# PEER first-quarter gate scatter moved to the two-bank form, ahead-panel low splits moved from VectorE to GpSimd, first adaLN row load issued earlier

A Trainium2 kernel in raw Bass, reviewed for correctness before it was run.

## The reference

~~~python
import jax, jax.numpy as jnp
from jax import lax
import numpy as np
D_MODEL = 1024
BATCH = 1
SEQ = 256
DEPTH = 2
N_MIXERS = 2
CONV_WIDTH = 3
MLA_HEADS = 8
Q_LORA = 384
KV_LORA = 256
QK_NOPE = 128
QK_ROPE = 64
QK_HEAD = QK_NOPE + QK_ROPE
V_HEAD = 128
ROPE_THETA = 10000.0
ATTN_BLOCK = 128
PEER_HEADS = 8
PEER_KEYS = 128
PEER_EXPERTS = PEER_KEYS * PEER_KEYS
PEER_DKEY = 256
PEER_HALF = PEER_DKEY // 2
PEER_TOPK = 16
PEER_CHUNK = 128
NORM_EPS = 1e-6
kernel_name = "hybrid_shortconv_mla_peer_adaln"
def rms_norm(x, g):
    xf = x.astype(jnp.float32)
    y = xf * lax.rsqrt(jnp.mean(xf * xf, axis=-1, keepdims=True) + NORM_EPS)
    return (y * g.astype(jnp.float32)).astype(x.dtype)
def modulate(x, g, shift, scale):
    return rms_norm(x, g) * (1 + scale[:, None, :]) + shift[:, None, :]
def short_conv_mixer(h, w_in, w_conv, w_out):
    b_gate, c_gate, v = jnp.split(h @ w_in, 3, axis=-1)
    u = c_gate * v
    conv = lax.conv_general_dilated(
        u, w_conv[:, None, :].astype(u.dtype), window_strides=(1,),
        padding=[(CONV_WIDTH - 1, 0)], dimension_numbers=("NWC", "WIO", "NWC"),
        feature_group_count=D_MODEL)
    return (b_gate * conv) @ w_out
def apply_rope(x, cos, sin):
    half = x.shape[-1] // 2
    x1, x2 = x[..., :half], x[..., half:]
    return jnp.concatenate([x1 * cos - x2 * sin, x1 * sin + x2 * cos], axis=-1)
def mla_mixer(h, positions, w_in, q_a_g, kv_a_g, w_qb, w_kvb, q_g, k_g, w_out):
    B, S, _ = h.shape
    q_lat, kv_lat, k_rope = jnp.split(h @ w_in, [Q_LORA, Q_LORA + KV_LORA], axis=-1)
    q = (rms_norm(q_lat, q_a_g) @ w_qb).reshape(B, S, MLA_HEADS, QK_HEAD)
    kv = (rms_norm(kv_lat, kv_a_g) @ w_kvb).reshape(B, S, MLA_HEADS, QK_NOPE + V_HEAD)
    k_nope, v = kv[..., :QK_NOPE], kv[..., QK_NOPE:]
    k = jnp.concatenate(
        [k_nope, jnp.broadcast_to(k_rope[:, :, None, :], (B, S, MLA_HEADS, QK_ROPE))], axis=-1)
    q = rms_norm(q, q_g)
    k = rms_norm(k, k_g)
    inv_freq = ROPE_THETA ** (-jnp.arange(0, QK_ROPE, 2, dtype=jnp.float32) / QK_ROPE)
    ang = positions[..., None].astype(jnp.float32) * inv_freq
    cos = jnp.cos(ang)[:, :, None, :].astype(h.dtype)
    sin = jnp.sin(ang)[:, :, None, :].astype(h.dtype)
    q = jnp.concatenate([q[..., :QK_NOPE], apply_rope(q[..., QK_NOPE:], cos, sin)], axis=-1)
    k = jnp.concatenate([k[..., :QK_NOPE], apply_rope(k[..., QK_NOPE:], cos, sin)], axis=-1)
    scale = QK_HEAD ** -0.5
    outs = []
    for start in range(0, S, ATTN_BLOCK):
        end = start + ATTN_BLOCK
        s = jnp.einsum("bqhd,bkhd->bhqk", q[:, start:end], k[:, :end]).astype(jnp.float32) * scale
        mask = (start + jnp.arange(ATTN_BLOCK))[:, None] >= jnp.arange(end)[None, :]
        p = jax.nn.softmax(jnp.where(mask, s, -jnp.inf), axis=-1).astype(v.dtype)
        outs.append(jnp.einsum("bhqk,bkhd->bqhd", p, v[:, :end]))
    o = jnp.concatenate(outs, axis=1).reshape(B, S, MLA_HEADS * V_HEAD)
    return o @ w_out
def peer_mixer(h, w_q, subkeys, u_tab, v_tab):
    B, S, D = h.shape
    tokens = h.reshape(-1, PEER_CHUNK, D)
    def chunk_fn(xc):
        C = xc.shape[0]
        q = (xc @ w_q).reshape(C, PEER_HEADS, 2, PEER_HALF)
        s = jnp.einsum("chpd,hpnd->chpn", q, subkeys).astype(jnp.float32)
        top_s, top_i = lax.top_k(s, PEER_TOPK)
        cand = top_s[:, :, 0, :, None] + top_s[:, :, 1, None, :]
        best_s, best_pos = lax.top_k(cand.reshape(C, PEER_HEADS, PEER_TOPK * PEER_TOPK), PEER_TOPK)
        ia = jnp.take_along_axis(top_i[:, :, 0], best_pos // PEER_TOPK, axis=-1)
        ib = jnp.take_along_axis(top_i[:, :, 1], best_pos % PEER_TOPK, axis=-1)
        expert = ia * PEER_KEYS + ib
        g = jax.nn.softmax(best_s, axis=-1).astype(xc.dtype)
        act = jax.nn.gelu(jnp.einsum("chkd,cd->chk", u_tab[expert], xc), approximate=False) * g
        return jnp.einsum("chk,chkd->cd", act, v_tab[expert])
    return lax.map(chunk_fn, tokens).reshape(B, S, D)
def setup_inputs(seed: int = 0) -> dict:
    key = jax.random.key(seed)
    ks = jax.random.split(key, 24)
    f32 = jnp.float32
    n_conv = (DEPTH + N_MIXERS - 1) // N_MIXERS
    n_mla = DEPTH // N_MIXERS
    D = D_MODEL
    def nrm(k, shape, std):
        return jax.random.normal(k, shape, f32) * std
    def gain(k, shape):
        return 1.0 + 0.02 * jax.random.normal(k, shape, f32)
    x = jax.random.normal(ks[0], (BATCH, SEQ, D), f32)
    c = jax.random.normal(ks[1], (BATCH, D), f32)
    positions = jnp.broadcast_to(jnp.arange(SEQ, dtype=jnp.int32)[None, :], (BATCH, SEQ))
    return {
        "x": x,
        "c": c,
        "positions": positions,
        "tok_norm": gain(ks[2], (DEPTH, D)),
        "ch_norm": gain(ks[3], (DEPTH, D)),
        "ada_w": nrm(ks[4], (DEPTH, D, 6 * D), 0.5 * D ** -0.5),
        "ada_b": nrm(ks[5], (DEPTH, 6 * D), 0.02),
        "conv_in_w": nrm(ks[6], (n_conv, D, 3 * D), D ** -0.5),
        "conv_w": nrm(ks[7], (n_conv, CONV_WIDTH, D), CONV_WIDTH ** -0.5),
        "conv_out_w": nrm(ks[8], (n_conv, D, D), D ** -0.5),
        "mla_in_w": nrm(ks[9], (n_mla, D, Q_LORA + KV_LORA + QK_ROPE), D ** -0.5),
        "q_a_norm": gain(ks[10], (n_mla, Q_LORA)),
        "kv_a_norm": gain(ks[11], (n_mla, KV_LORA)),
        "q_b_w": nrm(ks[12], (n_mla, Q_LORA, MLA_HEADS * QK_HEAD), Q_LORA ** -0.5),
        "kv_b_w": nrm(ks[13], (n_mla, KV_LORA, MLA_HEADS * (QK_NOPE + V_HEAD)), KV_LORA ** -0.5),
        "q_norm": gain(ks[14], (n_mla, QK_HEAD)),
        "k_norm": gain(ks[15], (n_mla, QK_HEAD)),
        "mla_out_w": nrm(ks[16], (n_mla, MLA_HEADS * V_HEAD, D), (MLA_HEADS * V_HEAD) ** -0.5),
        "peer_q_w": nrm(ks[17], (DEPTH, D, PEER_HEADS * PEER_DKEY), D ** -0.5),
        "peer_subkeys": nrm(ks[18], (DEPTH, PEER_HEADS, 2, PEER_KEYS, PEER_HALF), PEER_HALF ** -0.5),
        "peer_u": nrm(ks[19], (DEPTH, PEER_EXPERTS, D), D ** -0.5),
        "peer_v": nrm(ks[20], (DEPTH, PEER_EXPERTS, D), 0.5),
    }
def reference(x, c, positions, tok_norm, ch_norm, ada_w, ada_b, conv_in_w, conv_w, conv_out_w,
              mla_in_w, q_a_norm, kv_a_norm, q_b_w, kv_b_w, q_norm, k_norm, mla_out_w,
              peer_q_w, peer_subkeys, peer_u, peer_v):
    c_act = jax.nn.silu(c)
    for i in range(DEPTH):
        mod = c_act @ ada_w[i] + ada_b[i]
        sh1, sc1, g1, sh2, sc2, g2 = jnp.split(mod, 6, axis=-1)
        h = modulate(x, tok_norm[i], sh1, sc1)
        j = i // N_MIXERS
        if i % N_MIXERS == 0:
            y = short_conv_mixer(h, conv_in_w[j], conv_w[j], conv_out_w[j])
        else:
            y = mla_mixer(h, positions, mla_in_w[j], q_a_norm[j], kv_a_norm[j], q_b_w[j],
                          kv_b_w[j], q_norm[j], k_norm[j], mla_out_w[j])
        x = x + g1[:, None, :] * y
        h = modulate(x, ch_norm[i], sh2, sc2)
        x = x + g2[:, None, :] * peer_mixer(h, peer_q_w[i], peer_subkeys[i], peer_u[i], peer_v[i])
    return x
_drawn_inputs = setup_inputs
def setup_inputs(seed=0):
    import zlib
    import numpy as np
    out = dict(_drawn_inputs(seed))
    spreads = {}
    factors = {'tok_norm': 3.017,
     'ch_norm': 19.67,
     'q_a_norm': 8.0,
     'kv_a_norm': 8.0,
     'q_norm': 8.0,
     'k_norm': 8.0}
    for name, (base, spread) in spreads.items():
        noise = np.random.default_rng([zlib.crc32(name.encode()), seed]).standard_normal(out[name].shape)
        drawn = base * np.exp(spread * noise) if base else spread * noise
        out[name] = __import__('jax').numpy.asarray(drawn.astype(out[name].dtype))
    for name, factor in factors.items():
        out[name] = (out[name] * factor).astype(out[name].dtype)
    return out
~~~

## The kernel before

This version passed the check below.

Parts that the change does not touch are left out, as marked.

~~~python
from contextlib import ExitStack
import numpy as np
import concourse.bass as bass
from concourse import mybir
F32 = mybir.dt.float32
F32R = mybir.dt.float32r
BF16 = mybir.dt.bfloat16
F16 = mybir.dt.float16
U32 = mybir.dt.uint32
I32 = mybir.dt.int32
ALU = mybir.AluOpType
ACT = mybir.ActivationFunctionType
AX = mybir.AxisListType
P = 128
D = 1024
KB = D // P
T = 256
TT = T // P
HEADS = 8
Q_LORA, KV_LORA, ROPE, NOPE, VH = 384, 256, 64, 128, 128
HALF_ROPE = ROPE // 2
QB, KVB = Q_LORA // P, KV_LORA // P
KEYS, TOPK = 128, 16
PAIRS = 2 * HEADS
SEL = HEADS * TOPK
EPS = 1e-6
QK_HEAD = NOPE + ROPE
RAW = 4
HI, LO = 4, 2
HI_LEAD = HI - 1
ADA = 6
ADA_FIRST = 40
QUART = KEYS // 4
AHEAD = QUART
GT = 16
DUP = 4
AFTER = (1, 2, 3, 5, 6, 7)
SEARCH = [p for h in range(HEADS) for p in [("q", 2 * h), ("q", 2 * h + 1)] + ([("u", AFTER.index(h))] if h in AFTER else [])]
EARLY = len(AFTER)
POOL_AHEAD = 6
EXP_AFTER = 5
TURN = (11, 13)
SCATTER = 13
FIRST = KEYS // 8
def groups_after(j):
    n = AHEAD - EARLY - SCATTER
    return range((j - SCATTER) * FIRST // n, (j - SCATTER + 1) * FIRST // n)
QUAD = 4
CANDS = 64
CAND_ROWS = ((0, 0, 1, 16), (16, 1, 3, 8), (40, 4, 4, 4), (56, 8, 8, 1))
G_SCALE = 2.0 ** 14
NEG = -3.0e38
C_ID, C_ONE, C_MASK = 0, 128, 256
C_HEAD = 640
C_GROUP = C_HEAD + 15
C_FIRST = C_GROUP + 12
C_SPREAD = C_FIRST + 8
C_FREQ = C_SPREAD + 2 * P
C_N = C_FREQ + 1
V_TOK, V_CH, V_ADAB, V_CONV, V_QA, V_KVA, V_QN, V_KN = 0, 16, 32, 128, 152, 155, 157, 160
V_N = 164
STAGES = [("conv_in", 24), ("conv_out", 8), ("sel0", 22), ("ahead0", 26), ("mix0", 192), ("last0", 32),
# ... lines 63 to 73 left out
WIDTHS = {BASE["q_b"] + _j: 2 * Q_LORA for _j in range(6)} | {BASE["k_b"] + _j: 2 * KV_LORA for _j in range(4)}
MLA_ORDER = (3, 4, 5, 6, 0, 1, 2)
PAIRS_IN_ORDER = ("conv_in", "conv_out", "sel0", "mla_in", "mla_out", "sel1")
QB_ORDER = (4, 5, 0, 1, 2, 3)
TWO_PI = 2.0 * np.pi
# ... lines 79 to 82 left out
ROUND = 12582912.0
def program(nc, xT_in, c_in, pos_in, vec_in, con_in, ada_in, pan_in, key_in, iota_in, u_in, v_in, out):
    ctx = ExitStack()
    with ctx:
        def sb(name, shape, dt=F32):
            return ctx.enter_context(nc.sbuf_tensor(name, shape, dt))
        def sem(name):
            return ctx.enter_context(nc.semaphore(name))
# ... lines 91 to 182 left out
        banks = lambda b, n: ctx.enter_context(nc.psum_tensor(f"bank{b}", [P, n * 512], F32))
# ... lines 184 to 186 left out
        PAN = ps[0:2]
        STAT = ps[2]
        SC = ps[3:5]
        TR = ps[5:7]
        OV = ps[7]
        YB = ps[2:6]
        GB = ps[6:8]
        BC = (SC[0], SC[1], STAT, SC[0], SC[1])
        angle_a, angle_b = OV[:, 0:T], OV[:, T:2 * T]
        q_lat = [ps[5][:, 0:T], ps[6][:, 0:T], ps[5][:, T:2 * T]]
        VB = [ps[b] for b in (3, 4, 7, 1)]
        QN = [ps[b] for b in (0, 1, 5, 0)]
# ... lines 199 to 305 left out
        block = ctx.enter_context(nc.Block())
        def ring(stage, j, unroll=0, it=0):
            i = BASE[stage] + j
            step = unroll // RAW * 16
            return i % RAW, i % LO, it * step + 16 * (i // RAW + 1), it * unroll + (i + 1)
        @block.sync
        def _(sp):
            def load(src, index, stage, j, unroll=0, it=0, width=D):
                slot, _, _, n = ring(stage, j, unroll, it)
                sp.wait_ge(lo_done, n)
                sp.dma_start(raw[:, slot, 0:width], src[bass.ds(index, 1), :, 0:width].rearrange("o p n -> p (o n)")
                             ).then_inc(landed[slot], 16)
# ... lines 318 to 323 left out
            def load_experts(l):
# ... lines 325 to 338 left out
                for first in (0, 4):
# ... lines 340 to 342 left out
                    if l == 0 and first == 0:
                        sp.wait_ge(g_done, 2 + 64)
                        sp.dma_start(posi, pos_in.partition_broadcast(P)).then_inc(s_pos, 16)
            sp.dma_start(crow[:], c_in.partition_broadcast(P)).then_inc(s_c, 16)
# ... lines 347 to 391 left out
        def _(pe):
# ... lines 393 to 424 left out
            def first_pair(hi, lo, count, wait, acts=norm_act, fill=0):
                slots = []
                for half in range(2):
                    if half:
                        busy(STAT, fill)
                    pair_hi(hi, count, slots, acts, half * KB // 2, (half + 1) * KB // 2, wait if half == 0 else None)
                pair_lo(lo, count, slots, acts)
            def conv_pair():
# ... lines 433 to 435 left out
                first, second = range(KB // 2), range(KB // 2, KB)
                pe.wait_ge(lo_done, ring("conv_out", 0)[3] + RAW)
                pe.wait_ge(evac["conv_in"], 2 + 23)
                for k in first:
# ... lines 440 to 442 left out
                    block(0, k, w_hi, 1)
                pe.wait_ge(hi_done, ring("conv_out", 1)[3])
                pe.wait_ge(evac["conv_in"], 2 + 24)
                for k in first:
# ... lines 447 to 452 left out
                mm.then_inc(pair_lo_used, 1)
                pe.wait_ge(lo_done, ring("conv_out", 1)[3] + RAW)
                for k in second:
                    block(1, k, w_hi, 0)
# ... lines 457 to 493 left out
            def wait_split(stage, j, unroll, it):
                slot, lo_slot, _, n = ring(stage, j, unroll, it)
                pe.wait_ge(lo_done, n + RAW)
                return slot, lo_slot
            def wait_u(l, stage, j, unroll, it, nth):
# ... lines 499 to 501 left out
            def hi_then_lo(bank, stage, j, acts):
                hi_slot, lo_slot, _, n = ring(stage, j)
                pe.wait_ge(hi_done, n)
                for k in range(KB):
                    w = slice(k * P, (k + 1) * P)
                    pe.matmul(bank, w_hi[:, hi_slot, w], acts[0][k], start=(k == 0), stop=False)
                    pe.matmul(bank, w_hi[:, hi_slot, w], acts[1][k], start=False, stop=False)
                pe.wait_ge(lo_done, n + RAW)
                for k in range(KB):
                    w = slice(k * P, (k + 1) * P)
# ... lines 512 to 516 left out
            def wide_u_panel(l, stage, j, unroll, it, nth, bank):
                hi_slot, lo_slot, _, n = ring(stage, j, unroll, it)
                pe.wait_ge(hi_done, n)
                pe.wait_ge(pan_read[l], 2 + AHEAD + 16)
                pe.wait_ge(u_summed, nth)
                for k in range(KB):
                    w, a = slice(k * P, (k + 1) * P), slice(k * T, (k + 1) * T)
                    pe.matmul(bank[:, 0:2 * T], w_hi[:, hi_slot, w], act_two[:, :, a], start=(k == 0), stop=False,
                              skip_group_check=True)
                pe.wait_ge(lo_done, n + RAW)
                for k in range(KB):
                    w, a = slice(k * P, (k + 1) * P), slice(k * T, (k + 1) * T)
                    mm = pe.matmul(bank[:, 0:T], w_lo[:, lo_slot, w], act_hi[:, a], start=False, stop=(k == KB - 1),
                                   skip_group_check=True)
                mm.then_inc(pan_done, 1)
            def v_products(slots, par, e, t, halves=range(2)):
                a = slice(e * T + t * P, e * T + (t + 1) * P)
                for wt, parts in ((wt_hi, (0, 1)), (wt_lo, (0,))):
# ... lines 535 to 538 left out
                return mm
            def v_panel(stage, j, unroll, it, par, e):
                slots = wait_split(stage, j, unroll, it)
                for t in range(TT):
                    mm = v_products(slots, par, e, t)
                mm.then_inc(pan_done, 1)
            def scatter_side(l, par, count):
                pe.wait_ge(hot_ready, count)
                pe.wait_ge(g_read, count + 1)
                hb = hot_b[:, par, :].rearrange("p (t b) -> p t b", t=GT)
                hg = hot_g[:, par, :].rearrange("p (t a) -> p t a", t=GT)
                for t in range(GT):
                    o = t % (GT // 2) * 2 * QUART
                    mm = pe.matmul(GB[t // (GT // 2)][:, o:o + 2 * QUART], hb[:, t, :], hg[:, t, :], start=True,
                                   stop=True)
                mm.then_inc(g_done, 1)
            def scatter(l, par, count):
                pe.wait_ge(hot_ready, count)
                pe.wait_ge(g_read, count)
                hb = hot_b[:, par, :].rearrange("p (t b) -> p t b", t=GT)
                hg = hot_g[:, par, :].rearrange("p (t x a) -> p t x a", x=2, t=GT)
                for t in range(GT):
                    for x in range(2):
                        mm = pe.matmul(GB[par][:, t * QUART:(t + 1) * QUART], hb[:, t, :], hg[:, t, x, :],
                                       start=(x == 0), stop=(x == 1))
                mm.then_inc(g_done, 1)
            def peer(l):
                busy(SC[0], 4)
                block_square_sum(2 * l + 2)
                busy(SC[0], 2)
                spread_rstd(2 * l + 2)
                busy(SC[0], 4)
                pe.wait_ge(s_key, 16 * (l + 1))
                def scores(i, h, p):
                    pe.wait_ge(pan_read[l], i + 3)
# ... lines 574 to 585 left out
                def turn(t):
                    pe.wait_ge(dec_done, TT * l + t + 1)
                    for x in range(2):
                        chosen = eq[t].rearrange("p (n j) -> p n j", j=TOPK)[:, x * SEL:(x + 1) * SEL]
                        for j in range(TOPK):
                            pe.matmul(GB[t][:, x * P:(x + 1) * P], chosen[:, :, j], ident_b[:],
                                      start=(j == 0), stop=(j == TOPK - 1))
                    mm = pe.transpose(GB[t][:, 2 * P:3 * P], gate[:, t, :], ident)
                    mm.then_inc(idx_done, 1)
                for j in range(AHEAD - EARLY):
                    if j in TURN:
                        turn(TURN.index(j))
                    u_panel(l, f"ahead{l}", j, len(SEARCH) + 1 + j, PAN[j % 2])
                    for g in groups_after(j) if j >= SCATTER else ():
                        if g == 1:
                            pe.wait_ge(idx_copied, TT * (l + 1))
                        scatter(l, g % 2, 64 * l + g + 1)
                for n in range(4):
                    pe.matmul(YB[n][:], zero[:], act_hi[:, 0:512], start=True, stop=False, skip_group_check=True)
                for q in range(3):
                    with pe.Fori(0, 8) as it:
                        for s in range(2):
                            j = 64 * q + 4 * s
                            wide_u_panel(l, f"mix{l}", j, 8, it, it * 4 + (96 * l + 32 * q + 2 * s + 1), PAN[0])
                            pe.wait_ge(wt_ready, it * 2 + (64 * l + 16 * q + s + 1))
                            v_panel(f"mix{l}", j + 1, 8, it, s, 0)
# ... lines 612 to 659 left out
            def attention():
# ... lines 661 to 682 left out
                for k in range(KVB):
                    pe.wait_ge(lo_done, ring("v_b", k)[3] + RAW)
                    for n, bank in enumerate(VB):
                        a = slice(n // 2 * P, n // 2 * P + P)
# ... lines 687 to 818 left out
        def _(act):
            def split_hi(stage, j, unroll=0, it=0):
# ... lines 821 to 823 left out
                act.wait_ge(pan_done, n)
                nc.scalar.copy(w_hi[:, slot, 0:width], raw[:, slot, 0:width]).then_inc(hi_done, 1)
            def split_act(n, c0, width):
                act.wait_ge(f32_ready, n)
                nc.scalar.copy(act_hi[:, c0:c0 + width], lat[:, c0:c0 + width]).then_inc(act_hi_ready, 1)
            def warm(func):
                nc.scalar.activation(warm_to[:], eps[:], func)
# ... lines 831 to 845 left out
            def conv_high(k):
                act.wait_ge(conv_gated, k + 1 if k < KB // 2 else KB)
                if k >= KB // 2 + 2:
                    act.wait_ge(conv_split, k - 1)
                nc.scalar.copy(conv_act[0][k], conv_ps[k]).then_inc(conv_hi, 1)
            def residual_panels(stage, after):
                warm(ACT.Sqrt)
# ... lines 853 to 857 left out
            def gelu(l, stage, j, unroll, it, bank, slot):
                act.wait_ge(pan_done, ring(stage, j, unroll, it)[3] + HI)
                nc.scalar.activation(ring_g[:, bass.ds(slot * T, T)], bank[:, 0:T], ACT.Gelu).then_inc(pan_read[l], 1)
            def copy_low(l, stage, j, unroll, it, bank, slot):
                act.wait_ge(pan_done, ring(stage, j, unroll, it)[3] + HI)
                nc.scalar.copy(ring_g[:, bass.ds(slot * T, T)], bank[:, T:2 * T]).then_inc(lo_copied, 1)
            def gelu_sum(slot):
                g = ring_g[:, bass.ds(slot * T, T)]
                nc.scalar.activation(g, g, ACT.Gelu).then_inc(u_gelu, 1)
            def copy_gates(quarter, par, count, token0):
                act.wait_ge(g_done, count + 2)
                g = arena[:, quarter % 2 * QUART * T:(quarter % 2 + 1) * QUART * T].rearrange("p (a t) -> p a t", t=T)
                nc.scalar.copy(g[:, :, bass.ds(token0, GT)], GB[par][:].rearrange("p (t a) -> p a t", a=QUART)
                               ).then_inc(g_read, 1)
            def copy_first(quarter, count, token0):
                act.wait_ge(g_done, count + 2)
                g = arena[:, quarter % 2 * QUART * T:(quarter % 2 + 1) * QUART * T].rearrange("p (a t) -> p a t", t=T)
                for n in range(2):
                    i = nc.scalar.copy(g[:, :, bass.ds(token0 + n * (GT // 2), GT // 2)],
                                       GB[n][:].rearrange("p (t x a) -> p x a t", x=2, a=QUART)[:, 0])
                i.then_inc(g_first, 1)
            def split_weighted(par, count):
                act.wait_ge(w_mul, count)
                nc.scalar.copy(wt_hi[:, par, :], w32[:]).then_inc(wt_hi_ready, 1)
            def peer(l):
                rms_of(2 * l + 2)
# ... lines 884 to 886 left out
                for i, (kind, n) in enumerate(SEARCH):
                    split_hi(f"sel{l}", i + HI_LEAD)
                    if kind == "q":
                        act.wait_ge(pan_done, ring(f"sel{l}", i)[3] + HI)
                        nc.scalar.copy(q_sb[:, n % 2, :], PAN[i % 2][:, 0:T]).then_inc(pan_read[l], 1)
                    else:
                        gelu(l, f"sel{l}", i, 0, 0, PAN[i % 2], n)
                def turned(t):
# ... lines 895 to 897 left out
                    for n, to in enumerate((ia_t, ib_t)):
                        i = nc.scalar.copy(to[:, t * P * DUP:(t + 1) * P * DUP].rearrange("p (t r) -> p t r", r=DUP),
                                           GB[t][:, n * P:(n + 1) * P].unsqueeze(2).broadcast_to([P, P, DUP]))
                    i.then_inc(idx_copied, 1)
                    act.wait_ge(gate_parts, TT * l + t + 1)
                    for part, to in ((g_high, gh_t), (g_low, gl_t)):
# ... lines 904 to 906 left out
                for j in range(AHEAD - EARLY):
# ... lines 908 to 911 left out
                    if j == EXP_AFTER:
                        act.wait_ge(gate_in, l + 1)
                        nc.scalar.copy(keyx, top_i.rearrange("p t n -> p (t n)")).then_inc(keys_cast, 1)
                        nc.scalar.activation(gate, gate, ACT.Exp).then_inc(gate_exp, 1)
                        warm(ACT.Gelu)
                    if j == EXP_AFTER + 3:
                        act.wait_ge(ranks_ready, l + 1)
                        for x, f in enumerate((row_f, col_f)):
                            i = nc.scalar.copy(rank_places(1, x), f[:, SEL:2 * SEL].unsqueeze(2).broadcast_to([P, SEL, QUAD]))
                        i.then_inc(ranks_cast, 1)
                    for g in groups_after(j) if j >= SCATTER else ():
                        copy_gates(0, g % 2, 64 * l + g + 1, g * GT)
                split_weighted(0, 64 * l + 1)
                def split_part(part, ready, count, done):
                    act.wait_ge(ready, count)
                    nc.scalar.copy(part(wt_hi[:, 0, :]), part(w32[:])).then_inc(done, 1)
                def mix_body(q, it, end):
                        for s in range(2):
                            j = 64 * q + 4 * s
                            split_hi(f"mix{l}", j + HI_LEAD, 8, it)
                            copy_low(l, f"mix{l}", j, 8, it, PAN[0], it * 4 + 2 * s)
                            split_hi(f"mix{l}", j + 1 + HI_LEAD, 8, it)
# ... lines 934 to 983 left out
            act.wait_ge(rstd_spread, 1)
            nc.scalar.copy(rstd[:, T:2 * T], STAT[:, T:2 * T]).then_inc(rstd0_copied, 1)
            for j in range(2):
                split_hi("conv_in", j)
# ... lines 988 to 995 left out
            for it in range(2):
                for b in range(4):
                    for j in range(3):
                        split_hi("conv_in", 12 * it + 3 * b + j + HI_LEAD)
                    if it == 0:
                        conv_high(b)
            act.wait_ge(pan_done, ring("conv_in", 23)[3] + HI)
            for k in range(KB // 2, KB):
                conv_high(k)
# ... lines 1005 to 1014 left out
            def copy_keys(j):
                act.wait_ge(pan_done, ring("k_b", j)[3] + HI)
                c = slice(j * 2 * T, (j + 1) * 2 * T)
                nc.scalar.copy(kn[:, c], PAN[j % 2][:]).then_inc(evac["k_b"], 1)
                act.wait_ge(evac["k_b"], j + 1)
                nc.scalar.activation(sqk[:, c], kn[:, c], ACT.Square).then_inc(head_sq, 1)
# ... lines 1021 to 1025 left out
            root(STAT[:, 2:4], 2, TT, KV_LORA, lat_rms)
            act.wait_ge(pan_done, ring("mla_in", 3)[3] + HI)
            for x in range(2):
                i = nc.scalar.activation(sqkr[:, x * T:(x + 1) * T], TR[x][:, 0:T], ACT.Square)
# ... lines 1030 to 1032 left out
            for k in range(KVB):
                act.wait_ge(f32_ready, k + 1)
                nc.scalar.copy(kv_act[0][k], SC[k][:, 0:T]).then_inc(act_hi_ready, 1)
            act.wait_ge(trig_in, 1)
            nc.scalar.activation(sinb, sinb, ACT.Sin)
# ... lines 1038 to 1048 left out
            for k, count in ((0, 2), (2, 2), (1, 3)):
                act.wait_ge(f32_ready, KVB + count)
                nc.scalar.copy(norm_act[0][k], q_lat[k]).then_inc(act_hi_ready, 1)
            copy_keys(1)
            split_hi("q_b", 1)
# ... lines 1054 to 1057 left out
            for x in range(2):
                act.wait_ge(pan_done, ring("q_b", x)[3] + HI)
                nc.scalar.activation(sqr[:, x * 2 * T:(x + 1) * 2 * T], TR[x][:], ACT.Square).then_inc(rope_sq, 1)
                split_hi("q_b", 4 + x)
# ... lines 1062 to 1088 left out
            for i in range(HEADS + 3):
                if 2 <= i <= HEADS + 1:
                    act.wait_ge(p_tr, i - 1)
                    nc.scalar.copy(pT[:, i % 2, :], TR[i % 2][:, 0:384]).then_inc(p_copied, 1)
                if i < HEADS:
                    act.wait_ge(s_masked, i + 1)
# ... lines 1095 to 1099 left out
                if i >= 3:
                    h = i - 3
                    act.wait_ge(o_done, h + 1)
                    nc.scalar.copy(act_hi[:, h * T:(h + 1) * T], (OV, STAT)[h % 2][:, 0:T]).then_inc(o_hi, 1)
            residual_panels("mla_out", "sel1")
            peer(1)
        @block.gpsimd
        def _(pool):
            def split_lo(stage, j, unroll=0, it=0):
                slot, lo_slot, _, n = ring(stage, j, unroll, it)
                width = D if unroll else WIDTHS.get(BASE[stage] + j, D)
                pool.wait_ge(hi_done, n)
                if stage in PAIRS_IN_ORDER and LO <= j < 2 * LO:
                    pool.wait_ge(pair_lo_used, LO * PAIRS_IN_ORDER.index(stage) + j - LO + 1)
                else:
                    pool.wait_ge(pan_done, n + HI - LO)
                pool.tensor_tensor(w_lo[:, lo_slot, 0:width], raw[:, slot, 0:width],
                                   w_hi[:, slot, 0:width].bitcast(F32), ALU.subtract).then_inc(lo_done, 1)
            def select_panels(l):
                for j in range(len(SEARCH)):
                    split_lo(f"sel{l}", j)
                for j in range(POOL_AHEAD):
                    split_lo(f"ahead{l}", j)
            pool.wait_ge(s_const, 48)
            pool.wait_ge(rstd0_copied, 1)
            for half in range(2):
                c = slice(half * KB * T // 2, (half + 1) * KB * T // 2)
                by_block = lambda a: a.rearrange("p (k t) -> p k t", t=T)
                pool.tensor_tensor(by_block(act32[:, c]), by_block(xT[:, c]),
                                   rstd[:, T:2 * T].unsqueeze(1).broadcast_to([P, KB // 2, T]), ALU.mult).then_inc(by_rstd, 1)
            for j in range(24):
                split_lo("conv_in", j)
            for j in range(KB):
                split_lo("conv_out", j)
            select_panels(0)
            with pool.Fori(0, 96 - ADA_FIRST) as it:
                pool.wait_ge(ada1_used, it + 1)
                pool.sem_inc(ada_seen, 1)
                pool.dma_start(ada1[:], ada_in[bass.ds(it + ADA_FIRST, 1)].rearrange("o p n -> p (o n)")
                               ).then_inc(ada1_landed, 16)
            pool.wait_ge(lo_done, ring("last0", 31)[3] + RAW)
            for j in range(7):
                split_lo("mla_in", j)
            for stage, count in (("v_b", 2), ("k_b", 4), ("q_b", 6)):
                for j in range(count):
                    split_lo(stage, j)
            for j in range(KB):
                split_lo("mla_out", j)
            select_panels(1)
        @block.vector
        def _(dve):
            def split_lo(stage, j, unroll=0, it=0):
                slot, lo_slot, _, n = ring(stage, j, unroll, it)
                width = D if unroll else WIDTHS.get(BASE[stage] + j, D)
                dve.wait_ge(hi_done, n)
                dve.wait_ge(pan_done, n + HI - LO)
                dve.tensor_tensor(w_lo[:, lo_slot, 0:width], raw[:, slot, 0:width], w_hi[:, slot, 0:width].bitcast(F32),
                                  ALU.subtract).then_inc(lo_done, 1)
            def wait_product(stage, j, unroll=0, it=0):
                dve.wait_ge(pan_done, ring(stage, j, unroll, it)[3] + HI)
            def mod_col(l, s):
                return l * 48 + s * KB
# ... lines 1162 to 1171 left out
            def ada1_row(n, j):
                dve.wait_ge(ada1_landed, n * 16 + 16)
                dve.tensor_tensor_reduce(out=ada1[:], in0=ada1[:], in1=crow[:], scale=1.0, scalar=0.0, op0=ALU.mult,
                                         op1=ALU.add, accum_out=ada_sum[:, j:j + 1]).then_inc(ada1_used, 1)
            def inverse_rms(n):
                dve.wait_ge(rms_ready, n)
# ... lines 1178 to 1240 left out
            def select(l):
# ... lines 1242 to 1258 left out
                    dve.wait_ge(sc_done, 16 * l + 2 * h + 2)
                    sets = halves(h) + (pairs(h - 1) if h else [])
                    best_first(sets, 2)
                    best_second(sets)
                    add_halves()
                best_first(pairs(HEADS - 1))
                best_second(pairs(HEADS - 1))
                hk = lambda a: a.rearrange("p t (h k) -> p (t h) k", k=TOPK)
                bv = hk(best_v)
                lows = iter(range(POOL_AHEAD, SCATTER + 1))
                def next_lo():
                    split_lo(f"ahead{l}", next(lows))
                dve.tensor_tensor(hk(gate), bv, bv[:, :, 0:1].broadcast_to([P, TT * HEADS, TOPK]), ALU.subtract
                                  ).then_inc(gate_in, 1)
                if l == 0:
                    dve.wait_ge(s_iota, 32)
                    dve.tensor_copy(ident_b[:], ident)
                    dve.tensor_copy(iota[:], iota_w.rearrange("p (b r) -> p b r", r=GT)[:, :, 0])
                    dve.drain()
                rank = best_p.rearrange("p t n -> p (t n)")
                dve.tensor_scalar(dec_u[:, 0, :], rank, 3, None, ALU.logical_shift_right)
                dve.tensor_scalar(dec_u[:, 1, :], rank, 2, None, ALU.logical_shift_right)
                dve.drain()
                dve.tensor_scalar(row_f, dec_u[:, 0, :], 1.0, -1.0, ALU.max, ALU.add)
                dve.drain()
                dve.wait_ge(lo_done, ring(f"ahead{l}", POOL_AHEAD - 1)[3] + RAW)
                next_lo()
                dve.scalar_tensor_tensor(out=row_f, in0=dec_u[:, 1, :], scalar=-6.0, in1=row_f, op0=ALU.add, op1=ALU.max)
                dve.drain()
                dve.scalar_tensor_tensor(out=row_f, in0=rank, scalar=-48.0, in1=row_f, op0=ALU.add, op1=ALU.max)
                dve.drain()
                dve.tensor_scalar(col_f, row_f, 8.0, 8.0, ALU.mult, ALU.add)
                dve.tensor_scalar(from_f, row_f, 4.0, 24.0, ALU.mult, ALU.add)
                dve.drain()
                next_lo()
                dve.scalar_tensor_tensor(out=col_f, in0=row_f, scalar=16.0, in1=col_f, op0=ALU.mult, op1=ALU.min)
                dve.scalar_tensor_tensor(out=from_f, in0=row_f, scalar=48.0, in1=from_f, op0=ALU.add, op1=ALU.min)
                dve.drain()
                dve.tensor_tensor(col_f, col_f, from_f, ALU.min)
                dve.drain()
                dve.tensor_tensor(col_f, rank, col_f, ALU.subtract).then_inc(ranks_ready, 1)
                dve.drain()
                next_lo()
                for x, f in enumerate((row_f, col_f)):
                    dve.tensor_copy(rank_places(0, x), f[:, 0:SEL].unsqueeze(2).broadcast_to([P, SEL, QUAD]))
                dve.wait_ge(gate_exp, l + 1)
                dve.tensor_reduce(esum, hk(gate), AX.X, ALU.add)
                dve.drain()
                dve.reciprocal(esum, esum)
                next_lo()
                dve.drain()
                dve.tensor_tensor(hk(gate), hk(gate), esum.unsqueeze(2).broadcast_to([P, TT * HEADS, TOPK]), ALU.mult)
                for t in tiles:
                    if t == 1:
                        dve.wait_ge(ranks_cast, l + 1)
                    place = dec_f[t].rearrange("p (n r) -> p n r", r=QUAD).unsqueeze(2).broadcast_to(
                        [P, 2 * SEL, TOPK // QUAD, QUAD])
                    ranks = iota[:, 0:TOPK].rearrange("p (j r) -> p j r", r=QUAD).unsqueeze(1).broadcast_to([P, 2 * SEL, TOPK // QUAD, QUAD])
                    dve.tensor_tensor(eq[t].rearrange("p (n j r) -> p n j r", n=2 * SEL, r=QUAD), place, ranks, ALU.is_equal)
                    dve.drain()
                    next_lo()
                    if t == 0:
                        dve.wait_ge(keys_cast, l + 1)
                    else:
                        gate_part(l, 0)
                    grid = eq[t].rearrange("p (g k j) -> p g k j", g=2 * HEADS, k=TOPK)
                    dve.tensor_tensor(grid, grid, keyx[:, t * 2 * SEL:(t + 1) * 2 * SEL].rearrange("p (g j) -> p g j", j=TOPK)
                                      .unsqueeze(2).broadcast_to([P, 2 * HEADS, TOPK, TOPK]), ALU.mult)
                    dve.drain()
                    dve.sem_inc(dec_done, 1)
                    next_lo()
            each = lambda a, n, token0: (a[:, bass.ds(token0 * DUP, GT * DUP)].rearrange("p (t r) -> p t r", r=DUP)
                                         .unsqueeze(2).broadcast_to([P, GT, n // DUP, DUP]))
            wide = lambda a: a.rearrange("p (t b r) -> p t b r", t=GT, r=DUP)
            numbers = lambda a0, n: (iota[:, a0:a0 + n].rearrange("p (b r) -> p b r", r=DUP)
                                     .unsqueeze(1).broadcast_to([P, GT, n // DUP, DUP]))
            def second_key_hots(par, count, token0):
                dve.wait_ge(g_done, count)
                dve.tensor_tensor(wide(hot_b[:, par, :]), each(ib_t, KEYS, token0), numbers(0, KEYS), ALU.is_equal)
            def first_key_hots(quarter, par, token0):
                dve.tensor_tensor(wide(hot_a[:, par, :]), each(ia_t, QUART, token0),
                                  numbers(quarter * QUART, QUART), ALU.is_equal)
                dve.drain()
                for x, g in enumerate((gh_t, gl_t)):
                    part = hot_g[:, par, :].rearrange("p (t x a r) -> p t x a r", t=GT, x=2, r=DUP)[:, :, x]
                    i = dve.tensor_tensor(part, wide(hot_a[:, par, :]), each(g, QUART, token0), ALU.mult)
                i.then_inc(hot_ready, 1)
            def add_gates(quarter, nth, token0):
                dve.wait_ge(g_first, nth)
                g = arena[:, quarter % 2 * QUART * T:(quarter % 2 + 1) * QUART * T].rearrange("p (a t) -> p a t", t=T)
                for n in range(2):
                    two = GB[n][:].rearrange("p (t x a) -> p x a t", x=2, a=QUART)
                    to = g[:, :, bass.ds(token0 + n * (GT // 2), GT // 2)]
                    i = dve.tensor_tensor(to, two[:, 1], to, ALU.add)
                i.then_inc(g_read, 1)
            def sum_products(nth, bank, slot):
                dve.wait_ge(lo_copied, nth)
                g = ring_g[:, bass.ds(slot * T, T)]
                dve.tensor_tensor(g, bank[:, 0:T], g, ALU.add).then_inc(u_summed, 1)
            def weigh(slot, key, count, gelus=0):
                dve.drain()
                dve.wait_ge(g_read, count)
                if gelus:
                    dve.wait_ge(u_gelu, gelus)
# ... lines 1363 to 1368 left out
            def split_part(part, hi_done_of_part, count):
                dve.wait_ge(hi_done_of_part, count)
                return dve.tensor_tensor(part(wt_lo[:, 0, :]), part(w32[:]), part(wt_hi[:, 0, :]).bitcast(F32), ALU.subtract)
            def split_weighted(par, count):
                dve.wait_ge(wt_hi_ready, count)
                dve.tensor_tensor(wt_lo[:, par, :], w32[:], wt_hi[:, par, :].bitcast(F32), ALU.subtract
# ... lines 1375 to 1389 left out
            def experts(l):
                for j in range(SCATTER, AHEAD - EARLY):
                    for g in groups_after(j):
                        if g % (P // GT) == 0:
                            dve.wait_ge(idx_copied, TT * l + g // (P // GT) + 1)
                        second_key_hots(g % 2, 64 * l + g + 1, g * GT)
                        if g % (P // GT) == 0:
                            dve.wait_ge(gates_spread, TT * l + g // (P // GT) + 1)
                        first_key_hots(0, g % 2, g * GT)
                    split_lo(*((f"ahead{l}", j + 1) if j + 1 < AHEAD - EARLY else (f"mix{l}", 0)))
                    if j == SCATTER:
                        gate_part(l, 1)
                weigh(0, 0, 64 * l + 16 + 2)
                split_weighted(0, 64 * l + 1)
                def mix_body(q, it, end):
                    for s in range(2):
                        j = 64 * q + 4 * s
                        token0 = (it * 2 + s) * GT
                        split_lo(f"mix{l}", j + 1, 8, it)
                        second_key_hots(s, it * 2 + (64 * l + 16 * (q + 1) + s + 1), token0)
                        split_lo(f"mix{l}", j + 2, 8, it)
                        sum_products(it * 4 + (96 * l + 32 * q + 2 * s + 1), PAN[0], it * 4 + 2 * s)
# ... lines 1412 to 1414 left out
                        split_lo(f"mix{l}", j + 3, 8, it)
                        if end and s:
                            split_part(most, wt_hi_most, 3 * l + q + 1)
                        if l == 0:
                            ada1_row(it * 2 + (16 * q + s), s)
                        if not (end and s):
                            weigh(it * 4 + (2 * s + 2), it * 4 + (q % 2 * QUART + 2 * s + 2), 64 * l + 16 * (q + 1) + 2)
                        split_lo(f"mix{l}", j + 4, 8, it)
                        sum_products(it * 4 + (96 * l + 32 * q + 2 * s + 2), PAN[1], it * 4 + (2 * s + 1))
                        add_gates(q + 1, it * 2 + (48 * l + 16 * q + s + 1), token0)
                        if end and s:
                            weigh_part(rest, (q + 1) % 2 * QUART, w_mul)
                            split_part(rest, wt_hi_ready, it * 2 + (64 * l + 16 * q + s + 2)).then_inc(wt_ready, 1)
                        else:
                            split_weighted(1 - s, it * 2 + (64 * l + 16 * q + s + 2))
                    if l == 0:
                        modulation(it * 2 + (ADA_FIRST + 16 * q), 2)
                for q in range(3):
                    with dve.Fori(0, 7) as it:
# ... lines 1434 to 1698 left out
def shape_constants():
# ... lines 1700 to 1712 left out
    con[:, C_FREQ] = np.tile(freq.astype(np.float32), 4)
    return con
def kernel(x, c, positions, tok_norm, ch_norm, ada_w, ada_b, conv_in_w, conv_w, conv_out_w,
# ... lines 1716 to 1737 left out
    rope_in = [np.tile(mla_in_w[0][:, lora + h * HALF_ROPE:lora + (h + 1) * HALF_ROPE], (1, 4)) for h in range(2)]
# ... lines 1739 to 1747 left out
    ropes = lambda v: [np.tile(v[NOPE + h * HALF_ROPE:NOPE + (h + 1) * HALF_ROPE], 4)[:, None] for h in range(2)]
# ... lines 1749 to 1767 left out
    ins = [nc.dram_tensor("in_" + n, a.shape, mybir.dt.from_np(a.dtype), kind="ExternalInput").ap() for n, a in arrays.items()]
    out = nc.dram_tensor("out", (P, KB * T), F32, kind="ExternalOutput").ap()
# ... lines 1770 to 1773 left out
~~~

## The change

The change shortens the stretch between the top-k search and the expert mix. GpSimd now computes the low parts of all 26 "ahead" panels, so VectorE can run the top-k decoding without interruption, and the transposes and the scatter start two panels earlier. The first quarter's gates use the same path as the later quarters: `scatter_side` leaves high and low products side by side in both GB banks, ScalarE copies one and VectorE adds the other. The first late adaLN row is fetched before GpSimd's longer run of splits, so that it is ready when the mix begins.

~~~diff
--- before.py
+++ after.py
@@ -36,12 +36,11 @@
 DUP = 4
 AFTER = (1, 2, 3, 5, 6, 7)
 SEARCH = [p for h in range(HEADS) for p in [("q", 2 * h), ("q", 2 * h + 1)] + ([("u", AFTER.index(h))] if h in AFTER else [])]
 EARLY = len(AFTER)
-POOL_AHEAD = 6
 EXP_AFTER = 5
-TURN = (11, 13)
-SCATTER = 13
+TURN = (9, 11)
+SCATTER = 11
 FIRST = KEYS // 8
 def groups_after(j):
     n = AHEAD - EARLY - SCATTER
     return range((j - SCATTER) * FIRST // n, (j - SCATTER + 1) * FIRST // n)
@@ -551,18 +550,8 @@
                     o = t % (GT // 2) * 2 * QUART
                     mm = pe.matmul(GB[t // (GT // 2)][:, o:o + 2 * QUART], hb[:, t, :], hg[:, t, :], start=True,
                                    stop=True)
                 mm.then_inc(g_done, 1)
-            def scatter(l, par, count):
-                pe.wait_ge(hot_ready, count)
-                pe.wait_ge(g_read, count)
-                hb = hot_b[:, par, :].rearrange("p (t b) -> p t b", t=GT)
-                hg = hot_g[:, par, :].rearrange("p (t x a) -> p t x a", x=2, t=GT)
-                for t in range(GT):
-                    for x in range(2):
-                        mm = pe.matmul(GB[par][:, t * QUART:(t + 1) * QUART], hb[:, t, :], hg[:, t, x, :],
-                                       start=(x == 0), stop=(x == 1))
-                mm.then_inc(g_done, 1)
             def peer(l):
                 busy(SC[0], 4)
                 block_square_sum(2 * l + 2)
                 busy(SC[0], 2)
@@ -596,11 +585,9 @@
                     if j in TURN:
                         turn(TURN.index(j))
                     u_panel(l, f"ahead{l}", j, len(SEARCH) + 1 + j, PAN[j % 2])
                     for g in groups_after(j) if j >= SCATTER else ():
-                        if g == 1:
-                            pe.wait_ge(idx_copied, TT * (l + 1))
-                        scatter(l, g % 2, 64 * l + g + 1)
+                        scatter_side(l, g % 2, 64 * l + g + 1)
                 for n in range(4):
                     pe.matmul(YB[n][:], zero[:], act_hi[:, 0:512], start=True, stop=False, skip_group_check=True)
                 for q in range(3):
                     with pe.Fori(0, 8) as it:
@@ -863,13 +850,8 @@
                 nc.scalar.copy(ring_g[:, bass.ds(slot * T, T)], bank[:, T:2 * T]).then_inc(lo_copied, 1)
             def gelu_sum(slot):
                 g = ring_g[:, bass.ds(slot * T, T)]
                 nc.scalar.activation(g, g, ACT.Gelu).then_inc(u_gelu, 1)
-            def copy_gates(quarter, par, count, token0):
-                act.wait_ge(g_done, count + 2)
-                g = arena[:, quarter % 2 * QUART * T:(quarter % 2 + 1) * QUART * T].rearrange("p (a t) -> p a t", t=T)
-                nc.scalar.copy(g[:, :, bass.ds(token0, GT)], GB[par][:].rearrange("p (t a) -> p a t", a=QUART)
-                               ).then_inc(g_read, 1)
             def copy_first(quarter, count, token0):
                 act.wait_ge(g_done, count + 2)
                 g = arena[:, quarter % 2 * QUART * T:(quarter % 2 + 1) * QUART * T].rearrange("p (a t) -> p a t", t=T)
                 for n in range(2):
@@ -919,9 +901,9 @@
                         for x, f in enumerate((row_f, col_f)):
                             i = nc.scalar.copy(rank_places(1, x), f[:, SEL:2 * SEL].unsqueeze(2).broadcast_to([P, SEL, QUAD]))
                         i.then_inc(ranks_cast, 1)
                     for g in groups_after(j) if j >= SCATTER else ():
-                        copy_gates(0, g % 2, 64 * l + g + 1, g * GT)
+                        copy_first(0, 64 * l + g + 1, g * GT)
                 split_weighted(0, 64 * l + 1)
                 def split_part(part, ready, count, done):
                     act.wait_ge(ready, count)
                     nc.scalar.copy(part(wt_hi[:, 0, :]), part(w32[:])).then_inc(done, 1)
@@ -1117,9 +1099,9 @@
                                    w_hi[:, slot, 0:width].bitcast(F32), ALU.subtract).then_inc(lo_done, 1)
             def select_panels(l):
                 for j in range(len(SEARCH)):
                     split_lo(f"sel{l}", j)
-                for j in range(POOL_AHEAD):
+                for j in range(AHEAD - EARLY):
                     split_lo(f"ahead{l}", j)
             pool.wait_ge(s_const, 48)
             pool.wait_ge(rstd0_copied, 1)
             for half in range(2):
@@ -1130,14 +1112,17 @@
             for j in range(24):
                 split_lo("conv_in", j)
             for j in range(KB):
                 split_lo("conv_out", j)
+            def load_ada1(n):
+                pool.wait_ge(ada1_used, n + 1)
+                pool.sem_inc(ada_seen, 1)
+                pool.dma_start(ada1[:], ada_in[bass.ds(n + ADA_FIRST, 1)].rearrange("o p n -> p (o n)")
+                               ).then_inc(ada1_landed, 16)
+            load_ada1(0)
             select_panels(0)
-            with pool.Fori(0, 96 - ADA_FIRST) as it:
-                pool.wait_ge(ada1_used, it + 1)
-                pool.sem_inc(ada_seen, 1)
-                pool.dma_start(ada1[:], ada_in[bass.ds(it + ADA_FIRST, 1)].rearrange("o p n -> p (o n)")
-                               ).then_inc(ada1_landed, 16)
+            with pool.Fori(1, 96 - ADA_FIRST) as it:
+                load_ada1(it)
             pool.wait_ge(lo_done, ring("last0", 31)[3] + RAW)
             for j in range(7):
                 split_lo("mla_in", j)
             for stage, count in (("v_b", 2), ("k_b", 4), ("q_b", 6)):
@@ -1264,11 +1249,8 @@
                 best_first(pairs(HEADS - 1))
                 best_second(pairs(HEADS - 1))
                 hk = lambda a: a.rearrange("p t (h k) -> p (t h) k", k=TOPK)
                 bv = hk(best_v)
-                lows = iter(range(POOL_AHEAD, SCATTER + 1))
-                def next_lo():
-                    split_lo(f"ahead{l}", next(lows))
                 dve.tensor_tensor(hk(gate), bv, bv[:, :, 0:1].broadcast_to([P, TT * HEADS, TOPK]), ALU.subtract
                                   ).then_inc(gate_in, 1)
                 if l == 0:
                     dve.wait_ge(s_iota, 32)
@@ -1280,33 +1262,28 @@
                 dve.tensor_scalar(dec_u[:, 1, :], rank, 2, None, ALU.logical_shift_right)
                 dve.drain()
                 dve.tensor_scalar(row_f, dec_u[:, 0, :], 1.0, -1.0, ALU.max, ALU.add)
                 dve.drain()
-                dve.wait_ge(lo_done, ring(f"ahead{l}", POOL_AHEAD - 1)[3] + RAW)
-                next_lo()
                 dve.scalar_tensor_tensor(out=row_f, in0=dec_u[:, 1, :], scalar=-6.0, in1=row_f, op0=ALU.add, op1=ALU.max)
                 dve.drain()
                 dve.scalar_tensor_tensor(out=row_f, in0=rank, scalar=-48.0, in1=row_f, op0=ALU.add, op1=ALU.max)
                 dve.drain()
                 dve.tensor_scalar(col_f, row_f, 8.0, 8.0, ALU.mult, ALU.add)
                 dve.tensor_scalar(from_f, row_f, 4.0, 24.0, ALU.mult, ALU.add)
                 dve.drain()
-                next_lo()
                 dve.scalar_tensor_tensor(out=col_f, in0=row_f, scalar=16.0, in1=col_f, op0=ALU.mult, op1=ALU.min)
                 dve.scalar_tensor_tensor(out=from_f, in0=row_f, scalar=48.0, in1=from_f, op0=ALU.add, op1=ALU.min)
                 dve.drain()
                 dve.tensor_tensor(col_f, col_f, from_f, ALU.min)
                 dve.drain()
                 dve.tensor_tensor(col_f, rank, col_f, ALU.subtract).then_inc(ranks_ready, 1)
                 dve.drain()
-                next_lo()
                 for x, f in enumerate((row_f, col_f)):
                     dve.tensor_copy(rank_places(0, x), f[:, 0:SEL].unsqueeze(2).broadcast_to([P, SEL, QUAD]))
                 dve.wait_ge(gate_exp, l + 1)
                 dve.tensor_reduce(esum, hk(gate), AX.X, ALU.add)
                 dve.drain()
                 dve.reciprocal(esum, esum)
-                next_lo()
                 dve.drain()
                 dve.tensor_tensor(hk(gate), hk(gate), esum.unsqueeze(2).broadcast_to([P, TT * HEADS, TOPK]), ALU.mult)
                 for t in tiles:
                     if t == 1:
@@ -1315,9 +1292,8 @@
                         [P, 2 * SEL, TOPK // QUAD, QUAD])
                     ranks = iota[:, 0:TOPK].rearrange("p (j r) -> p j r", r=QUAD).unsqueeze(1).broadcast_to([P, 2 * SEL, TOPK // QUAD, QUAD])
                     dve.tensor_tensor(eq[t].rearrange("p (n j r) -> p n j r", n=2 * SEL, r=QUAD), place, ranks, ALU.is_equal)
                     dve.drain()
-                    next_lo()
                     if t == 0:
                         dve.wait_ge(keys_cast, l + 1)
                     else:
                         gate_part(l, 0)
@@ -1325,9 +1301,8 @@
                     dve.tensor_tensor(grid, grid, keyx[:, t * 2 * SEL:(t + 1) * 2 * SEL].rearrange("p (g j) -> p g j", j=TOPK)
                                       .unsqueeze(2).broadcast_to([P, 2 * HEADS, TOPK, TOPK]), ALU.mult)
                     dve.drain()
                     dve.sem_inc(dec_done, 1)
-                    next_lo()
             each = lambda a, n, token0: (a[:, bass.ds(token0 * DUP, GT * DUP)].rearrange("p (t r) -> p t r", r=DUP)
                                          .unsqueeze(2).broadcast_to([P, GT, n // DUP, DUP]))
             wide = lambda a: a.rearrange("p (t b r) -> p t b r", t=GT, r=DUP)
             numbers = lambda a0, n: (iota[:, a0:a0 + n].rearrange("p (b r) -> p b r", r=DUP)
@@ -1395,11 +1370,15 @@
                         second_key_hots(g % 2, 64 * l + g + 1, g * GT)
                         if g % (P // GT) == 0:
                             dve.wait_ge(gates_spread, TT * l + g // (P // GT) + 1)
                         first_key_hots(0, g % 2, g * GT)
-                    split_lo(*((f"ahead{l}", j + 1) if j + 1 < AHEAD - EARLY else (f"mix{l}", 0)))
+                        if g:
+                            add_gates(0, 64 * l + g, (g - 1) * GT)
                     if j == SCATTER:
                         gate_part(l, 1)
+                dve.wait_ge(lo_done, ring(f"ahead{l}", AHEAD - EARLY - 1)[3] + RAW)
+                split_lo(f"mix{l}", 0)
+                add_gates(0, 64 * l + FIRST, (FIRST - 1) * GT)
                 weigh(0, 0, 64 * l + 16 + 2)
                 split_weighted(0, 64 * l + 1)
                 def mix_body(q, it, end):
                     for s in range(2):
@@ -1420,9 +1399,9 @@
                         if not (end and s):
                             weigh(it * 4 + (2 * s + 2), it * 4 + (q % 2 * QUART + 2 * s + 2), 64 * l + 16 * (q + 1) + 2)
                         split_lo(f"mix{l}", j + 4, 8, it)
                         sum_products(it * 4 + (96 * l + 32 * q + 2 * s + 2), PAN[1], it * 4 + (2 * s + 1))
-                        add_gates(q + 1, it * 2 + (48 * l + 16 * q + s + 1), token0)
+                        add_gates(q + 1, it * 2 + (64 * l + 16 * (q + 1) + s + 1), token0)
                         if end and s:
                             weigh_part(rest, (q + 1) % 2 * QUART, w_mul)
                             split_part(rest, wt_hi_ready, it * 2 + (64 * l + 16 * q + s + 2)).then_inc(wt_ready, 1)
                         else:
~~~

## The check

The check is the build for the chip, then a run in the instruction-level simulator with its race detector on. The run must end, and the outputs must be finite and agree with the reference within bounds. The ways it can end:

A. it passes
B. a data race: two accesses to the same memory (SBUF, PSUM or DRAM) that nothing orders, a PSUM bank conflict among them
C. a semaphore race: a wait that different increments can meet, or an increment or clear that is not ordered with a wait and can change what the wait sees
D. deadlock or hang: instructions wait on each other for ever, whether the build finds the cycle, the simulator stops, or the run times out
E. NaN or inf turns up in an output or on the way
F. wrong values: finite, but they differ from the reference by more than the check allows
G. a read of memory that was never written or still holds another tile's data, or an access out of bounds
H. the build refuses the kernel: no space, an operand or instruction that the hardware rules do not allow, or a check of the builder such as low-precision accumulation
I. the chip stops the program with an error

## The review, before the run

**Group schedule.** With `SCATTER = 11`, n is 15. Panels 11 to 24 take groups 0 to 13, and panel 25 takes groups 14 and 15. All 16 groups are covered once on PE, ACT and DVE.

**Counts.**
- `g_first` now rises 64 times per layer. Group g−1 waits for `64 * l + g`, group 15 for `64 * l + FIRST`, and the mix for `64 * l + 16 * (q + 1) + s + 1`. These agree.
- `g_read` still rises 64 times per layer, now only from DVE. With its offset of 2, `pe.wait_ge(g_read, count + 1)` makes group g wait for the add of group g−1.
- ACT's `g_done >= count + 2` is right for the same offset.
- Group 15's add comes before `weigh(0, 0, 64 * l + 16 + 2)`, which begins with a drain.

**Deadlock.** DVE issues group g's hots before it adds group g−1, so PE, ACT and DVE form a chain and not a cycle. This holds at panel 25 with its two groups. `turn(0)` at panel 9 needs ACT's casts from iteration 5, and `turn(1)` at panel 11 needs those from iteration 8 too; all of these depend only on panels up to 8. `load_ada1(0)` needs `ada1_used >= 1` before `select_panels(0)`. Where that first increment comes from is not shown; the other semaphores suggest an initial offset.

**Low splits.** GpSimd's `split_lo` waits on `hi_done` and `pan_done`, as DVE's did. DVE's wait on `lo_done` for ahead panel 25 orders the hand-over of `lo_done` to its own increments. `w_lo` reuse is guarded by `pan_done`.

**Layout.** `hot_g` is written as (t x a). `scatter_side` writes 64 columns per token, eight tokens per bank. `copy_first` and `add_gates` read x=0 and x=1 of the same order. The numerics match the path already used by the mix.

**GB banks at the first group (least trusted).** `turn(1)` at panel 11 fills `GB[1][:, 0:3 * P]`: two index blocks and the transposed gates. ACT reads the index blocks in `turned(1)` and then increments `idx_copied`. The gate block is consumed around `gate_part(l, 1)` and `gate_parts`.

The old `scatter` put group 0 in GB[0] only. Before group 1 touched GB[1], PE executed `if g == 1: pe.wait_ge(idx_copied, TT * (l + 1))`. Group 1's `hot_ready` also came after `gate_part(l, 1)` in DVE's order.

The new `scatter_side` writes both banks for every group, through `GB[t // (GT // 2)]`. Tokens 8 to 15 of group 0 overwrite all 512 columns of GB[1], including `turn(1)`'s output. The wait on `idx_copied` has been deleted and nothing replaces it.

For l = 0, g = 0 the remaining waits are:
- `hot_ready >= 1`: DVE reaches it after `idx_copied >= 1` and `gates_spread >= 1`, which are tile 0's only. DVE calls `gate_part(l, 1)` after that increment.
- `g_read >= 2`: already true from the offset. For l = 1 it is 66, met by layer 0.
- `u_panel` 11 between them: `nth` is 22 + 1 + 11 = 34. With the offset of 2 this means ACT's gelu of panel 9. `hi_done` for panel 11 comes from ACT's iteration 8.

None of these follows `turned(1)`, which itself has to wait for PE's `turn(1)`. So PE's matmuls into GB[1] and ACT's copies from GB[1] are unordered. The page "PSUM — Partial Sum Buffer" of the Trainium skill says that TensorE writing a bank and quadrant while another engine reads it is a collision. Even if ACT usually wins during `u_panel` 11, a race detector looks for an ordering edge and there is none. If PE won, tile 1's indices would be scatter products.

Turn 0 in GB[0] stays safe, because `hot_ready` follows tile 0's `idx_copied` and `gates_spread`.

Chances: A 8%, B 80%, C 2%, D 5%, E 0%, F 3%, G 1%, H 1%, I 0%.

Forecast: B

## The result

The version failed with a data race.

~~~text
PsumBankConflict: PSUM bank conflict (core 0): PE WRITE(bank7) and the earlier Activation READ(bank7) both use PSUM bank 7, partitions 0-31, and nothing orders them: the earlier instruction is Activation instruction #164 and engine PE is only synchronized with Activation instructions through #159. Two engines may not access one 2048-byte PSUM bank within the same 32-partition quadrant at the same time, reads included and whether or not their bytes overlap (here partitions 0-127 on Activation and 0-127 on PE): the bank is one single-ported RAM per partition and the hardware does not arbitrate. On trn2 the NEFF runs to completion and NRT reports TRAINIUM_NC_ERROR_TYPE_PSUM_COLLISION (NRT_EXEC_COMPLETED_WITH_ERR, code 1004), a colliding read can return corrupted data and a colliding Activation or DVE write is mostly dropped; measured for every pairing of a PE write, an Activation read or write and a DVE read or write in one block, clean across quadrants and across banks. Order the two with a semaphore wait, or put them on different banks. (neuron-cc's scheduler fences such pairs, in a pass concourse does not run; Tile serializes the accesses to each PSUM bank.)
Prior Instruction I-8778 : ACT TensorCopy out=[dt.bfloat16@ib_t_set+512:[[1024, 128], [1, 512]]] in=[dt.float32@bank7_set+128:[[512, 128], [1, 128], [0, 4]]]  update:S[chosen_experts_repeated]++1
Current Instruction I-3440 :  PE Matmult out=[dt.float32@bank7_set:[[512, 128], [1, 64]]] in=[dt.float16@hot_g_set+512:[[2048, 128], [1, 64]], dt.bfloat16@hot_b_set+1024:[[4096, 128], [1, 128]]] start_tensor_calc=True stop_tensor_calc=True tile_size=(128, 128) tile_position=(0, 0) 
~~~

## The repair

A later version passed the same check. Against the failing version:

~~~diff
--- before.py
+++ after.py
@@ -580,18 +580,20 @@
                             pe.matmul(GB[t][:, x * P:(x + 1) * P], chosen[:, :, j], ident_b[:],
                                       start=(j == 0), stop=(j == TOPK - 1))
                     mm = pe.transpose(GB[t][:, 2 * P:3 * P], gate[:, t, :], ident)
                     mm.then_inc(idx_done, 1)
                 for j in range(AHEAD - EARLY):
                     if j in TURN:
                         turn(TURN.index(j))
                     u_panel(l, f"ahead{l}", j, len(SEARCH) + 1 + j, PAN[j % 2])
                     for g in groups_after(j) if j >= SCATTER else ():
+                        if g == 0:
+                            pe.wait_ge(idx_copied, TT * (l + 1))
                         scatter_side(l, g % 2, 64 * l + g + 1)
                 for n in range(4):
                     pe.matmul(YB[n][:], zero[:], act_hi[:, 0:512], start=True, stop=False, skip_group_check=True)
                 for q in range(3):
                     with pe.Fori(0, 8) as it:
                         for s in range(2):
                             j = 64 * q + 4 * s
                             wide_u_panel(l, f"mix{l}", j, 8, it, it * 4 + (96 * l + 32 * q + 2 * s + 1), PAN[0])
                             pe.wait_ge(wt_ready, it * 2 + (64 * l + 16 * q + s + 1))
~~~

## Why

**The fault.** Two edits to PE's code in `peer` combine. The call `scatter(l, g % 2, ...)` became `scatter_side(l, g % 2, ...)`. The lines `if g == 1:` and `pe.wait_ge(idx_copied, TT * (l + 1))` were deleted.

The old `scatter` wrote one bank per group, `GB[par]`, so group 0 touched only GB[0]. After `turn(1)`, GB[1] was first overwritten by group 1, behind the deleted wait. `scatter_side` writes `GB[t // (GT // 2)]`, so every group writes both banks, and group 0 reaches GB[1] at t = 8.

**The message, decoded.** `GB = ps[6:8]`, so bank 7 is GB[1].
- The earlier ACT copy reads `bank7_set+128` with a fourfold repeat and writes `ib_t_set+512`. In `turned`, `GB[t][:, n * P:(n + 1) * P]` with n = 1 starts at column 128. `t * P * DUP` with t = 1 is 512. This is the second copy of `turned(1)`, and its update is the `idx_copied` increment.
- The PE matmul reads `hot_g_set+512` and `hot_b_set+1024`. With 64 and 128 columns per token, both give parity 0 and t = 8. Then `o` is 0 and the bank is GB[1], as printed.
- Group 0 is the first group that fits. Had its GB[1] write come before ACT's read, that pair would itself have been unordered, and the read would have been the current instruction.

**Why nothing orders them.** PE runs `turn(1)`, then `u_panel` 11, then group 0. The waits in `scatter_side` for group 0 are these:
- `hot_ready` needs DVE's group 0 hots. DVE waits there for `idx_copied` and `gates_spread` of `TT * l + 1`, which are tile 0's counts.
- `g_read` is satisfied by the offset and, in layer 1, by layer 0's adds.

The tool confirms the gap: PE is synchronized with ACT through #159, and the read is #164. In this run the read came first in time, but nothing required it to.

**The repair.** It adds two lines: `if g == 0:` and `pe.wait_ge(idx_copied, TT * (l + 1))`. The value is 2 for layer 0 and 4 for layer 1, so both tiles' index copies must be complete before group 0 writes either bank. The increment sits on the reading copy itself. This is a true ordering and not a silenced check.

It closes no cycle. PE issues `turn(1)` before the wait, and ACT increments `idx_copied` before it waits for `gate_parts`. The passing run agrees.

The wait is slightly wider than needed. Tokens 0 to 7 go to GB[0], which is already safe, so the wait could stand just before t = 8 (not run).

**Not involved.** The repair leaves the following as they were, and that version passed: the low splits on GpSimd, `load_ada1`, the new `TURN` and `SCATTER`, `copy_first`, the `add_gates` calls and their counts.

**Not settled.** The transposed gates in `GB[1][:, 2 * P:3 * P]` are read by code that is not printed. DVE's `gate_part(l, 1)` comes after group 0's `hot_ready`, and the repair does not wait for it. Since the repaired version passed the race detector, that block is presumably read on ACT before `idx_copied` rises; this is inferred from the pass.

## On a chip

Yes: the Trainium skill's page "PSUM — Partial Sum Buffer" records a TensorE write meeting a ScalarE read of the same bank and quadrant as a measured collision, with corrupted reads and status 1004, and the tool message says the same. It would do harm when the timing makes the two meet, or when PE gets there first and tile 1's indices are read from scatter products, by the code's layout; neither was run on a chip.

## The review in hindsight

The review was right in letter, place and mechanism. The deciding step was to compare the bank index of the two scatter functions, `GB[par]` against `GB[t // (GT // 2)]`. It then asked what the deleted `pe.wait_ge(idx_copied, TT * (l + 1))` had protected. Listing the remaining waits before group 0 that could lead back to ACT (`hot_ready`, `g_read`, and `u_panel` 11 with its `nth` of 34) showed that none of them follows `turned(1)`.

Its remark that ACT may win in time while no edge exists matches the message, where the ACT read is the earlier access.

One point stayed loose. It said that the gate block "is consumed around `gate_part(l, 1)` and `gate_parts`" without saying which engine reads the bank. The lines that would tell are left out above, and the passing repair suggests that the `idx_copied` wait covers that block too.

Its open question about the first increment of `ada1_used` turned out harmless, since the repaired version keeps `load_ada1(0)` in place and runs to the end.

## What to carry to other kernels

When a code path is replaced by a sibling that spreads its output over different PSUM banks, list again which banks the first trip touches and what was last left in each. A wait tied to one trip, such as `if g == 1`, may record when a bank used to be overwritten first; if that moment moves to an earlier trip, the wait must move with it unless another edge orders the pair. Lines deleted with an old call deserve the same trace as lines added: name the reader each deleted wait protected and find the edge that protects it now.
